# A change to a kernel

A Trainium2 kernel in Tile. Each change is traced through the code before it is run; then its result is given, and at the end why.

## The inputs

From the reference program:

~~~python
D_MODEL = 1024
BATCH = 1
SEQ = 512
DEPTH = 1
SB_HEADS = 8
SB_HEAD_DIM = 64
SB_WIDTH = SB_HEADS * SB_HEAD_DIM
SB_BLOCK = 128
GLA_HEADS = 4
GLA_DK = 64
GLA_DV = 128
GLA_KW = GLA_HEADS * GLA_DK
GLA_VW = GLA_HEADS * GLA_DV
GLA_RANK = 16
GLA_TAU = 16.0
GLA_CHUNK = 64
D_FF = 2816
CONV_WIDTH = 3
EPS = 1e-6
IN_SIZES = (SB_WIDTH, SB_WIDTH, SB_WIDTH,
            GLA_KW, GLA_KW, GLA_VW, GLA_VW,
            GLA_RANK,
            D_MODEL, D_MODEL)
IN_TOTAL = sum(IN_SIZES)
DEPTH_2 = 2
N_MIXERS = 2
N_A_LAYERS = (DEPTH_2 + 1) // 2
N_B_LAYERS = DEPTH_2 // 2
CHUNK = 128
GATE_WIDTH = D_MODEL
GATE_GROUPS = 8
GATE_GROUP_DIM = GATE_WIDTH // GATE_GROUPS
WINDOW_DILATIONS = ((128, 1), (512, 4), (2048, 16))
N_DIL_GROUPS = len(WINDOW_DILATIONS)
ATT_HEADS = 8
HEAD_DIM = 64
ATT_WIDTH = ATT_HEADS * HEAD_DIM
N_BUCKETS = 32
MAX_EXACT = N_BUCKETS // 2
REL_MAX_DISTANCE = max(w for w, _ in WINDOW_DILATIONS)
D_FF_2 = 4 * D_MODEL
NEG_INF = -1e30
def setup_inputs(seed=0):
    out = dict(first_inputs(seed))
    for name, value in second_inputs(seed + 1).items():
        if name != "x":
            out[name + "_2"] = value
    return out
def setup_inputs(seed=0):
    import zlib
    import numpy as np
    out = dict(_drawn_inputs(seed))
    spreads = {}
    factors = {'b_gate': 8.0,
     'b_alpha': 2.968,
     'gla_norm_g': 6.777,
     'norm_ffn_g': 3.176,
     'conv_b': 8.0,
     'a_ln_g_2': 2.889,
     'a_ln_b_2': 7.053}
    for name, (base, spread) in spreads.items():
        noise = np.random.default_rng([zlib.crc32(name.encode()), seed]).standard_normal(out[name].shape)
        drawn = base * np.exp(spread * noise) if base else spread * noise
        out[name] = __import__('jax').numpy.asarray(drawn.astype(out[name].dtype))
    for name, factor in factors.items():
        out[name] = (out[name] * factor).astype(out[name].dtype)
    return out
~~~

## The kernel

This version passes the check below. Parts that the changes do not touch are left out, as marked.

~~~python
import math
from contextlib import ExitStack
import concourse.bass as bass
import concourse.tile as tile
from concourse import mybir
from concourse.masks import make_identity
F32 = mybir.dt.float32
F32R = mybir.dt.float32r
BF16 = mybir.dt.bfloat16
ACTF = mybir.ActivationFunctionType
ALU = mybir.AluOpType
AX = mybir.AxisListType
PSUM = bass.MemoryType.PSUM
P = 128
EAGER = 1
DEPTH = 2
SBD = 2
PN = 2
SBE = 0
WARM = 10
ZB = 4
QB = 2
WB = 2
MB = 5
VAR = 1
D = 1024
KC = D // P
S = 512
NT = S // P
EPS = 1e-6
DFF = 2816
DFF2 = 4096
W_IN = 5136
O_SBQ, O_SBK, O_SBV = 0, 512, 1024
O_GQ, O_GK, O_GV, O_GR, O_GA, O_GSB, O_GGL = 1536, 1792, 2048, 2560, 3072, 3088, 4112
NEG = -1e30
VROWS = [
# ... lines 38 to 40 left out
FFN_PARTS = [(0, 10), (10, 12)]
def rev(ap):
    *head, (step, n) = ap.ap
    return bass.AP(ap.tensor, ap.offset + step * (n - 1), [*head, [-step, n]])
class Weights:
    def __init__(self, tc, ctx, raw_bufs=3, part_bufs=3):
        self.nc = tc.nc
        self.raw = ctx.enter_context(tc.tile_pool(name="wraw", bufs=raw_bufs))
        self.part = ctx.enter_context(tc.tile_pool(name="wpart", bufs=part_bufs))
# ... lines 50 to 54 left out
        self.tiles = {}
# ... lines 56 to 58 left out
    def add(self, name, pieces, k, cut):
        u = len(self.units)
        self.units.append((name, pieces, k))
        for j in range(2):
            self.halves.append((name, u, k, cut, j))
    def _dma(self, u, between=None):
        name, pieces, k = self.units[u]
        if between:
            (k0, kn, c0, cn, ap), = pieces
            pieces = [(k0, kn, c0 + 128 * i, 128, ap[:, :, 128 * i : 128 * i + 128]) for i in range(2)]
        t = self.raw.tile([P, 2048], F32, tag="wr", name="wr")
        v = t[:, : k * 256].rearrange("p (k c) -> p k c", k=k)
        for i, (k0, kn, c0, cn, ap) in enumerate(pieces):
            self.nc.sync.dma_start(out=v[:, k0 : k0 + kn, c0 : c0 + cn], in_=ap)
            if between:
                between(i)
        self.tiles[u] = v
    def _split(self, i):
# ... lines 77 to 89 left out
        hi = self.part.tile([P, 1024], F32R, tag="wh", name="wh")
        lo = self.part.tile([P, 1024], F32R, tag="wl", name="wl")
# ... lines 92 to 98 left out
    def presplit(self, n):
        while self.ns < n:
            self._split(self.ns)
            self.ns += 1
    def warm(self, n_dma, between=None):
        while self.nd < min(n_dma, len(self.units)):
            self._dma(self.nd, between)
            self.nd += 1
    def take(self, name):
        i = self.pos
        self.pos += 1
        assert self.halves[i][0] == name, (self.halves[i][0], name)
        u = self.halves[i][1]
        while self.nd <= min(u + self.ahead_dma, len(self.units) - 1):
            self._dma(self.nd)
            self.nd += 1
        while self.ns <= min(i + self.ahead_split, len(self.halves) - 1):
            self._split(self.ns)
            self.ns += 1
        return self.parts.pop(i)
class Kernel:
    def __init__(self, ctx, tc, I, out, start="mix", stop=None):
        self.ctx, self.tc, self.nc, self.I, self.out = ctx, tc, tc.nc, I, out
        self.start, self.stop = start, stop
        nc = self.nc
        self.const = ctx.enter_context(tc.tile_pool(name="const", bufs=1))
        self.W = Weights(tc, ctx)
        self.xgp = ctx.enter_context(tc.tile_pool(name="xg", bufs=8))
        self.hp = ctx.enter_context(tc.tile_pool(name="h", bufs=1))
        self.nrm = None
        self.pd = ctx.enter_context(tc.tile_pool(name="pd", bufs=7-ZB, space=PSUM))
        self.pa = ctx.enter_context(tc.tile_pool(name="pa", bufs=4, space=PSUM))
        self.h = [self.hp.tile([P, S], F32, name=f"h{c}") for c in range(KC)]
        self.bg = []
        self.ident = self.const.tile([P, P], F32, name="ident")
        self.eps = self.const.tile([P, 1], F32, name="eps")
        nc.vector.memset(self.eps, EPS)
        self.ones = self.const.tile([P, P], F32, name="ones")
        nc.vector.memset(self.ones, 1.0)
        self.plan()
    def plan(self):
        I, W = self.I, self.W
        w_in = I["w_in"][0].rearrange("(k p) c -> p k c", p=P)
        def cols(ap, c0, n=256):
            return ap[:, :, c0 : c0 + n]
        def whole(name, ap, c0, cut="c"):
            W.add(name, [(0, KC, 0, 256, cols(ap, c0))], KC, cut)
        order = ["mix", "ffn", "gat", "mlp0", "dil", "mlp1"]
        on = set(order[order.index(self.start):])
        if "mix" in on:
            for j in range(2):
                whole("sbq", w_in, O_SBQ + 256 * j)
                whole("sbk", w_in, O_SBK + 256 * j)
                whole("sbv", w_in, O_SBV + 256 * j, "k")
            whole("gk", w_in, O_GK)
            whole("gq", w_in, O_GQ)
            for j in range(2):
                whole("gv", w_in, O_GV + 256 * j, "k")
            for j in range(2):
                whole("gr", w_in, O_GR + 256 * j)
            for j in range(4):
                whole("gsb", w_in, O_GSB + 256 * j)
            wbs = I["w_branch_sb"][0].rearrange("(k p) c -> p k c", p=P)
            wbg = I["w_branch_gla"][0].rearrange("(k p) c -> p k c", p=P)
            for j in range(4):
                whole("ggl", w_in, O_GGL + 256 * j)
                W.add("br", [(0, 4, 0, 256, cols(wbs, 256 * j)), (4, 4, 0, 256, cols(wbg, 256 * j))], KC, "c")
            wo = I["w_out"][0].rearrange("(k p) c -> p k c", p=P)
            for j in range(4):
                whole("wo", wo, 256 * j)
        def down(name, ap, k0, kn):
            w = ap.rearrange("(k p) c -> p k c", p=P)
            for j in range(4):
                for u in range(2):
                    k = kn // 2
                    a = w[:, k0 + k * u : k0 + k * (u + 1), 256 * j : 256 * j + 256]
                    W.add(name, [(0, k, 0, 256, a)], k, "c")
        if "ffn" in on:
            wi = I["w_ffn_in"][0].rearrange("(k p) c -> p k c", p=P)
            for c0, cn in FFN_PARTS:
                for j in range(cn // 2):
                    whole("fa", wi, (c0 + 2 * j) * P)
                    whole("fg", wi, DFF + (c0 + 2 * j) * P)
                down("fd", I["w_ffn_out"][0], c0, cn)
        if "gat" in on:
            wi = I["a_w_in_2"][0].rearrange("(k p) c -> p k c", p=P)
            for j in range(4):
                whole("av", wi, D + 256 * j, "k")
            for j in range(4):
                whole("au", wi, 256 * j)
            wo = I["a_w_out_2"][0].rearrange("(k p) c -> p k c", p=P)
            for j in range(4):
                whole("ao", wo, 256 * j)
        for l in range(2):
            if f"mlp{l}" in on:
                wu = I["w_up_2"][l].rearrange("(k p) c -> p k c", p=P)
                for part in range(2):
                    for j in range(8):
                        whole("mu", wu, 2048 * part + 256 * j)
                    if l == 1 and part == 1:
                        wd = I["w_down_2"][l].rearrange("(k p) c -> p k c", p=P)
# ... lines 200 to 204 left out
            if l == 0 and "dil" in on:
                wq = I["b_w_qkv_2"][0].rearrange("(k p) c -> p k c", p=P)
                for g in range(3):
                    for j in range(2):
                        whole("bv", wq, 3072 + 512 * g + 256 * j, "k")
                for j in range(4):
                    for g in range(3):
# ... lines 212 to 216 left out
    def load_consts(self):
        nc, I, const = self.nc, self.I, self.const
        if self.start != "mix":
            nc.scalar.dma_start(out=self.ident, in_=I["c_ident"])
        self.vec = const.tile([P, 100], F32, name="vec")
        self.cw = const.tile([P, 66], F32, name="cw")
        with self.tc.tile_pool(name="cst", bufs=1, side="right", reuse_waits="tile") as tp:
            rows = tp.tile([P, P], F32, name="rows")
# ... lines 225 to 232 left out
            rows2 = tp.tile([P, P], F32, name="rows2")
            nc.gpsimd.dma_start(out=rows2[:66, :], in_=I["conv_w"][0].rearrange("w (r p) -> (w r) p", p=P))
            ps = self.pa.tile([P, S], F32, tag="z", name="psv", bufs=ZB)
# ... lines 236 to 239 left out
        self.gfm = const.tile([P, KC], F32, name="gfm")
        f, m = self.vo["norm_final_g"], self.vo["mix_norm_g_2"]
        nc.vector.tensor_tensor(out=self.gfm, in0=self.vec[:, f : f + KC], in1=self.vec[:, m : m + KC], op=ALU.mult)
        self.identb = const.tile([P, P], BF16, name="identb")
        self.maskb = const.tile([P, P], BF16, name="maskb")
        self.gmask = const.tile([P, P], F32, name="gmask")
        with self.tc.tile_pool(name="cst2", bufs=1, side="right", reuse_waits="tile") as tp:
            t = tp.tile([P, 2 * P], F32, name="tri2")
# ... lines 248 to 251 left out
        self.gsel = const.tile([P, 16], F32, name="gsel")
# ... lines 253 to 255 left out
        self.bsel = const.tile([4, 4 * P], F32, name="bsel")
        nc.gpsimd.dma_start(out=self.bsel, in_=I["c_bsel"])
    def late_consts(self):
        with self.tc.issue_after(self.last_mm.ins):
            self.load_consts()
        yield
    def col(self, name, c):
        r = self.vo[name] + c
        return self.vec[:, r : r + 1]
    def bank(self):
        return self.pd.tile([P, S], F32, tag="d", name="dps")
    def pump(self, n=PN):
        for _ in range(n):
            while self.bg:
                try:
                    next(self.bg[0])
                    break
                except StopIteration:
                    self.bg.pop(0)
    def drain(self):
        while self.bg:
            self.pump()
    def mm3(self, ps, wh, wl, xh, xl, first, last):
        t = self.nc.tensor
        t.matmul(out=ps, lhsT=wh, rhs=xh, start=first, stop=False)
        t.matmul(out=ps, lhsT=wh, rhs=xl, start=False, stop=False)
        self.last_mm = t.matmul(out=ps, lhsT=wl, rhs=xh, start=False, stop=last)
    def dense_b(self, name, xs, evac):
        for i in range(2):
            wh, wl = self.W.take(name)
            ps = self.bank()
            for k in range(len(xs)):
                self.mm3(ps, wh[:, k, :], wl[:, k, :], xs[k][0], xs[k][1], k == 0, k == len(xs) - 1)
            evac(i, ps)
            self.pump()
    def mm3a(self, ps, xh, xl, wh, wl, first, last):
        t = self.nc.tensor
        t.matmul(out=ps, lhsT=xh, rhs=wh, start=first, stop=False, skip_group_check=True)
        t.matmul(out=ps, lhsT=xh, rhs=wl, start=False, stop=False, skip_group_check=True)
        t.matmul(out=ps, lhsT=xl, rhs=wh, start=False, stop=last, skip_group_check=True)
    def dense_a(self, name, xs, evac, tok=lambda a, n: a[:, n * P : (n + 1) * P]):
        banks = [self.bank() for _ in range(2)]
        views = [banks[n // 2][:, 256 * (n % 2) : 256 * (n % 2) + 256] for n in range(NT)]
        for j in range(2):
            wh, wl = self.W.take(name)
            for n in range(NT):
                for k in range(4):
                    kk = 4 * j + k
                    xh, xl = xs[kk]
                    self.mm3a(views[n], tok(xh, n), tok(xl, n), wh[:, k, :], wl[:, k, :], kk == 0 and n % 2 == 0, kk == KC - 1)
                if j == 1 and n % 2 == 1:
                    evac(n - 1, views[n - 1])
                    evac(n, views[n])
            self.pump()
    def split_ps(self, ps, hi, lo, scale=None):
        nc = self.nc
        if scale is None:
            a = nc.scalar.copy(out=hi, in_=ps)
            b = nc.vector.tensor_tensor(out=lo, in0=ps, in1=hi.bitcast(F32), op=ALU.subtract)
        else:
            a = nc.scalar.activation(out=hi, in_=ps, func=ACTF.Identity, scale=scale)
            b = nc.vector.scalar_tensor_tensor(out=lo, in0=ps, scalar=scale, in1=hi.bitcast(F32), op0=ALU.mult, op1=ALU.subtract)
        return a, b
    def xg_tiles(self):
        xh = [self.xgp.tile([P, S], F32R, tag="xh", name="xh") for _ in range(KC)]
        xl = [self.xgp.tile([P, S], F32R, tag="xl", name="xl") for _ in range(KC)]
        return list(zip(xh, xl))
    STAGES = ["mix", "ffn", "gat", "mlp0", "dil", "mlp1"]
    def run_stage(self, stage):
        if stage != "mix" and stage == self.start:
            self.load_consts()
            for _ in self.load_h():
                pass
            n = Norm(self, stage)
            for c in range(KC):
                n.chunk(c)
            self.norm = n.finish()
        getattr(self, {"mix": "mixing", "ffn": "ffn", "gat": "gating", "mlp0": "mlp", "dil": "dilated", "mlp1": "mlp"}[stage])(*([1] if stage == "mlp1" else []))
    def norm_x(self):
        nc, I = self.nc, self.I
        x = I["x"][0].rearrange("(t p) d -> p t d", p=P)
        xs = self.xg_tiles()
        rb = self.xrp.tile([P, S], F32, name="xrb")
        rcol = self.xrp.tile([P, NT], F32, name="xrcol")
        with self.tc.tile_pool(name="p0", bufs=1, side="right", reuse_waits="tile") as tp:
            xt = tp.tile([P, NT, D], F32, name="xt")
            g8 = tp.tile([KC, P], F32, name="g8")
            gc = tp.tile([P, KC], F32, name="gc")
            nc.sync.dma_start(out=g8, in_=I["norm_mix_g"][0].rearrange("(r p) -> r p", p=P))
            nc.sync.dma_start(out=xt[:, :, 0:256], in_=x[:, :, 0:256])
            nc.scalar.preload_act_table_set("sqrt_and_others")
            self.W.warm(1, lambda i: [nc.sync.dma_start(out=xt[:, :, 256 * b : 256 * b + 256], in_=x[:, :, 256 * b : 256 * b + 256]) for b in range(1, 4)] if i == 0 else None)
            warm = tp.tile([P, S], BF16, name="warm")
            nc.vector.memset(warm, 0.0)
# ... lines 350 to 353 left out
            pg = self.pa.tile([P, S], F32, tag="o", name="pg", bufs=1)
# ... lines 355 to 357 left out
            for c in range(KC):
                if c < 4 or c == 7:
                    ps = self.pa.tile([P, S], F32, tag="z", name="px", bufs=ZB)
                elif c < 6:
                    ps = self.bank()
                else:
                    ps = self.pa.tile([P, S], F32, tag="o", name="px", bufs=1)
                for t in range(NT):
                    nc.tensor.transpose(ps[:, t * P : (t + 1) * P], xt[:, t, c * P : (c + 1) * P], self.ident)
                a, b = self.split_ps(ps, xs[c][0], xs[c][1], gc[:, c : c + 1])
                xps.append(ps)
                if c == 1 or c == KC - 1:
                    after = ExitStack()
                    after.enter_context(self.tc.issue_after(a.ins))
# ... lines 372 to 377 left out
            ss = tp.tile([P, NT], F32, name="ss")
            with after:
# ... lines 380 to 382 left out
                for t in range(NT):
                    junk = tp.tile([P, D], F32, tag="junk", name="junk", bufs=2)
                    nc.scalar.activation(out=junk, in_=xt[:, t, :], func=ACTF.Square, accum_out=ss[:, t : t + 1])
            root = nc.scalar.activation(out=ss, in_=ss, func=ACTF.Sqrt, scale=1.0 / D, bias=self.eps)
            with self.tc.issue_after(root.ins):
                nc.scalar.preload_act_table_set("natural_log_exp_and_others")
            nc.vector.reciprocal(out=rcol, in_=ss)
            ps = self.pa.tile([P, S], F32, tag="o", name="prb", bufs=1)
            for t in range(NT):
                dg = tp.tile([P, P], F32, tag="dg", name="dg", bufs=2)
                nc.vector.tensor_scalar(out=dg, in0=self.ident, scalar1=rcol[:, t : t + 1], scalar2=None, op0=ALU.mult)
                nc.tensor.matmul(out=ps[:, t * P : (t + 1) * P], lhsT=self.ones, rhs=dg, start=True, stop=True)
            nc.scalar.copy(out=rb, in_=ps)
        self.rb, self.rcol = rb, rcol
        return xs
    def load_h(self):
        nc = self.nc
        x = self.I["x"][0].rearrange("(t p) d -> p t d", p=P)
        with self.tc.tile_pool(name="lh", bufs=4) as tp:
            xt = []
            for t in range(NT):
                a = tp.tile([P, D], F32, tag="xr", name="xr")
                nc.gpsimd.dma_start(out=a, in_=x[:, t, :])
                xt.append(a)
            for c in range(KC):
                ps = self.pa.tile([P, S], F32, tag="z", name="psx", bufs=ZB)
# ... lines 409 to 412 left out
    def mixing(self):
        nc, tc, I = self.nc, self.tc, self.I
        ctx = ExitStack()
        with ctx:
            self.xrp = ctx.enter_context(tc.tile_pool(name="xrp", bufs=1, side="right", reuse_waits="tile"))
            xs = self.norm_x()
            keep = ctx.enter_context(tc.tile_pool(name="mixk", bufs=1, side="right", reuse_waits="tile"))
            osb = [(keep.tile([P, S], F32R, name=f"osh{j}"), keep.tile([P, S], F32R, name=f"osl{j}")) for j in range(4)]
            ctx2 = ExitStack()
            with ctx2:
                g = ctx2.enter_context(tc.tile_pool(name="mixg", bufs=1, reuse_waits="tile"))
                gq = [g.tile([P, S], F32, name=f"gq{j}") for j in range(2)]
                gk = [g.tile([P, S], F32, name=f"gk{j}") for j in range(2)]
                gv = [g.tile([P, S], F32, name=f"gv{n}") for n in range(NT)]
                ga = g.tile([32, S], F32, name="ga")
                with tc.tile_pool(name="sb", bufs=1, reuse_waits="tile") as sb:
                    self.sb_phase(xs, sb, osb, gq, gk, gv, ga)
                self.gates = ctx.enter_context(tc.tile_pool(name="gates", bufs=1, side="right", reuse_waits="tile"))
                keep2 = ctx.enter_context(tc.tile_pool(name="mixo", bufs=1, side="right", reuse_waits="tile"))
                ogl = [(keep2.tile([P, S], F32R, name=f"ogh{j}"), keep2.tile([P, S], F32R, name=f"ogl{j}")) for j in range(4)]
                with tc.tile_pool(name="glat", bufs=1, reuse_waits="tile") as gt:
                    self.gla_phase(xs, gt, gq, gk, gv, ga, ogl)
            self.branches(xs, osb, ogl)
    def sb_phase(self, xs, sb, osb, gq, gk, gv, ga):
        nc = self.nc
        self.onesr = sb.tile([P, S], F32, name="onesr")
        nc.gpsimd.memset(self.onesr, 1.0)
        def project(j):
            qs = [sb.tile([P, 2, S], F32R, tag="qs", name="qs", bufs=QB) for _ in range(2)]
            kh = [sb.tile([P, 2, S], F32R, tag="kh", name="kh", bufs=QB) for _ in range(2)]
            kl = [sb.tile([P, 2, S], F32R, tag="kl", name="kl", bufs=QB) for _ in range(2)]
            v = [sb.tile([P, 256], F32, tag=f"v{n}", name="v", bufs=2) for n in range(NT)]
            halves = [slice(0, 64), slice(64, P)]
            def evac_q(i, ps):
                t = sb.tile([P, S], F32, tag="qk", name="q", bufs=2)
                self.scaled(t, ps, 0.125)
                for e, rows in enumerate(halves):
                    hi = qs[i][rows, e, :]
                    nc.scalar.copy(out=hi, in_=t[rows, :])
                    nc.vector.tensor_tensor(out=qs[i][halves[1 - e], e, :], in0=t[rows, :], in1=hi.bitcast(F32), op=ALU.subtract)
            def evac_k(i, ps):
                t = sb.tile([P, S], F32, tag="qk", name="k", bufs=2)
                self.scaled(t, ps)
                for e, rows in enumerate(halves):
                    hi = kh[i][rows, e, :]
                    lo = kl[i][rows, e, :]
                    nc.scalar.copy(out=hi, in_=t[rows, :])
                    nc.vector.tensor_tensor(out=lo, in0=t[rows, :], in1=hi.bitcast(F32), op=ALU.subtract)
                    nc.scalar.copy(out=kh[i][halves[1 - e], e, :], in_=t[rows, :])
                    nc.gpsimd.tensor_copy(out=kl[i][halves[1 - e], e, :], in_=lo)
            self.dense_b("sbq", xs, evac_q)
            self.dense_b("sbk", xs, evac_k)
            self.dense_a("sbv", xs, lambda n, ps: nc.scalar.activation(out=v[n], in_=ps, func=ACTF.Copy, scale=self.rcol[:, n : n + 1]))
            for i in range(2):
                self.bg.append(self.sb_pair(sb, qs[i], kh[i], kl[i], v, i, osb[2 * j + i]))
        self.bg.append(self.late_consts())
        project(0)
        project(1)
        self.alpha_in(xs, sb, ga)
        self.dense_b("gk", xs, lambda i, ps: self.scaled(gk[i], ps))
        self.dense_b("gq", xs, lambda i, ps: self.scaled(gq[i], ps, 0.125))
        for j in range(2):
            self.dense_a("gv", xs, lambda n, ps: nc.scalar.activation(out=gv[n][:, 256 * j : 256 * j + 256], in_=ps, func=ACTF.Copy, scale=self.rcol[:, n : n + 1]))
        self.drain()
    def scaled(self, out, ps, by=1.0):
        nc, rb = self.nc, self.rb
        rb = rb[: ps.shape[0], :]
        if by == 1.0:
            nc.vector.tensor_tensor(out=out, in0=ps, in1=rb, op=ALU.mult)
        else:
            nc.vector.scalar_tensor_tensor(out=out, in0=ps, scalar=by, in1=rb, op0=ALU.mult, op1=ALU.mult)
    def alpha_in(self, xs, sb, ga):
        nc = self.nc
        raw = sb.tile([P, KC, 16], F32, name="war")
        nc.gpsimd.dma_start(out=raw, in_=self.I["w_in"][0].rearrange("(k p) c -> p k c", p=P)[:, :, O_GA : O_GA + 16])
        w = sb.tile([P, KC, 32], F32R, name="wa")
        nc.vector.tensor_copy(out=w[:, :, 0:16], in_=raw)
        nc.vector.tensor_tensor(out=w[:, :, 16:32], in0=raw, in1=w[:, :, 0:16].bitcast(F32), op=ALU.subtract)
        ps = self.bank()
        for k in range(KC):
            nc.tensor.matmul(out=ps[:32, :], lhsT=w[:, k, :], rhs=xs[k][0], start=k == 0, stop=False)
            nc.tensor.matmul(out=ps[:32, :], lhsT=w[:, k, :], rhs=xs[k][1], start=False, stop=k == KC - 1)
        self.scaled(ga, ps[:32, :])
    def softplus(self, m, x):
        nc = self.nc
        nc.scalar.activation(out=m, in_=m, func=ACTF.Exp)
        nc.scalar.activation(out=m, in_=m, func=ACTF.Ln, bias=1.0)
        nc.vector.tensor_tensor(out=m, in0=x, in1=m, op=ALU.max)
    def sb_pair(self, sb, qs, kh, kl, v, i, dst):
        nc = self.nc
        wt = [sb.tile([P, NT, S], F32, tag="wt", name="wt", bufs=WB) for _ in range(2)]
        def weights(t, e):
            n = P * (t + 1)
            z = self.pa.tile([P, S], F32, tag="z", name="z", bufs=ZB)[:, :n]
            q = qs[:, e, t * P : t * P + P]
            nc.tensor.matmul(out=z, lhsT=q, rhs=kh[:, e, :n], start=True, stop=False)
            nc.tensor.matmul(out=z, lhsT=q, rhs=kl[:, e, :n], start=False, stop=False)
            nc.tensor.matmul(out=z[:, n - P :], lhsT=self.identb, rhs=self.maskb, start=False, stop=True)
            m = sb.tile([P, S], F32, tag="m", name="m", bufs=MB)[:, :n]
            if e < VAR:
                nc.scalar.activation(out=m, in_=z, func=ACTF.Abs)
                nc.scalar.activation(out=m, in_=m, func=ACTF.Exp, scale=-1.0)
                nc.scalar.activation(out=m, in_=m, func=ACTF.Ln, bias=1.0)
                nc.vector.scalar_tensor_tensor(out=m, in0=z, scalar=0.0, in1=m, op0=ALU.max, op1=ALU.add)
            else:
                nc.vector.tensor_scalar(out=m, in0=z, scalar1=40.0, scalar2=None, op0=ALU.min)
                self.softplus(m, z)
            nc.vector.tensor_tensor_scan(out=rev(m), data0=self.onesr[:, :n], data1=rev(m), initial=0.0, op0=ALU.mult, op1=ALU.add)
            nc.vector.tensor_tensor(out=m, in0=z, in1=m, op=ALU.subtract)
            nc.scalar.activation(out=m, in_=m, func=ACTF.Exp)
            return m
        def turn(t, e, m):
            pt = self.pa.tile([P, S], F32, tag="z", name="pt", bufs=ZB)
            for c in range(t + 1):
                nc.tensor.transpose(pt[:, c * P : c * P + P], m[:, c * P : c * P + P], self.ident)
            nc.scalar.copy(out=wt[e][:, : t + 1, t * P : t * P + P], in_=pt[:, : P * (t + 1)].rearrange("p (c t) -> p c t", t=P))
        todo = []
        for t in range(NT):
            for e in range(2):
                todo.append((t, e, weights(t, e)))
                if len(todo) > SBD:
                    turn(*todo.pop(0))
                yield
        for a in todo:
            turn(*a)
        po = self.pa.tile([P, S], F32, tag="o", name="po", bufs=1)
        for c in range(NT):
            for e in range(2):
                hc = 128 * i + 64 * e
                nc.tensor.matmul(out=po[64 * e : 64 * e + 64, P * c :], lhsT=v[c][:, hc : hc + 64], rhs=wt[e][:, c, P * c :], start=c == 0, stop=c == NT - 1)
        self.split_ps(po, *dst)
        yield
    def gla_phase(self, xs, gt, gq, gk, gv, ga, ogl):
        nc = self.nc
        gr = [gt.tile([P, S], F32, name=f"gr{j}") for j in range(4)]
        self.bg.append(self.gla(gt, gq, gk, gv, gr, ga, ogl))
        for j in range(2):
            self.dense_b("gr", xs, lambda i, ps: self.scaled(gr[2 * j + i], ps))
        self.gsb = []
        for j in range(4):
            def evac(i, ps):
                t = self.gates.tile([P, S], F32, tag="gsb", name="gsb", bufs=8)
                self.scaled(t, ps)
                self.gsb.append(t)
            self.dense_b("gsb", xs, evac)
        self.drain()
    def gla(self, gt, gq, gk, gv, gr, ga, ogl):
        nc = self.nc
        wu = gt.tile([32, 256], F32, name="wu")
        smask = gt.tile([P, S], F32, name="smask")
# ... lines 563 to 567 left out
        for p in range(2):
            ps = self.pa.tile([P, S], F32, tag="z", name="pa", bufs=ZB)
            nc.tensor.matmul(out=ps, lhsT=wu[:, p * P : (p + 1) * P], rhs=ga, start=True, stop=True)
            u = gt.tile([P, S], F32, tag="u", name="u", bufs=2)
            m = gt.tile([P, S], F32, tag="m", name="m", bufs=2)
# ... lines 573 to 575 left out
            cum = gt.tile([P, S], F32, tag="cum", name="cum", bufs=1)
# ... lines 577 to 579 left out
            diff = gt.tile([P, S], F32, tag="u", name="diff", bufs=2)
            nc.vector.tensor_tensor(out=diff.rearrange("p (n c) -> p n c", c=64), in0=cv, in1=last.broadcast_to([P, 8, 64]), op=ALU.subtract)
            d = gt.tile([P, 8], F32, name=f"dec{p}")
            nc.scalar.activation(out=d, in_=cv[:, :, 63], func=ACTF.Exp, scale=-1.0 / 16)
            dec.append(d)
            yield
            ki = gt.tile([P, S], F32, name=f"ki{p}")
            eq = gt.tile([P, S], F32, tag="m", name="eq", bufs=2)
            nc.scalar.activation(out=diff, in_=diff, func=ACTF.Exp, scale=1.0 / 16)
            nc.vector.tensor_tensor(out=diff, in0=diff, in1=gk[p], op=ALU.mult)
            nc.scalar.activation(out=ki, in_=cum, func=ACTF.Exp, scale=1.0 / 16)
            nc.vector.tensor_tensor(out=ki, in0=ki, in1=gk[p], op=ALU.mult)
            nc.scalar.activation(out=eq, in_=cum, func=ACTF.Exp, scale=-1.0 / 16)
            nc.vector.tensor_tensor(out=gq[p], in0=gq[p], in1=eq, op=ALU.mult)
            pt = self.pa.tile([P, S], F32, tag="z", name="pt", bufs=ZB)
            for n in range(NT):
                nc.tensor.transpose(pt[:, n * P : (n + 1) * P], diff[:, n * P : (n + 1) * P], self.ident)
            ket = gt.tile([P, S], F32, tag="ket", name="ket", bufs=1)
            nc.scalar.copy(out=ket, in_=pt)
            yield
            states = gt.tile([P, 7, P], F32, name=f"st{p}")
            pds = [self.pa.tile([P, S], F32, tag="z", name="pds", bufs=ZB) for _ in range(2)]
            for c in range(7):
# ... lines 603 to 614 left out
                else:
                    nc.vector.scalar_tensor_tensor(out=states[:, c, :], in0=states[:, c - 1, :], scalar=d[:, c : c + 1], in1=src, op0=ALU.mult, op1=ALU.add)
            st.append((ki, states))
            yield
        os_ = []
        pss = self.pa.tile([P, S], F32, tag="o", name="pss", bufs=1)
        def inner(h):
            p, rows = h // 2, slice(64 * (h % 2), 64 * (h % 2) + 64)
            ki = st[p][0]
            pt = self.pa.tile([P, S], F32, tag="z", name="patt", bufs=ZB)
            for n in range(NT):
                sl = slice(n * P, (n + 1) * P)
                nc.tensor.matmul(out=pt[:, sl], lhsT=ki[rows, sl], rhs=gq[p][rows, sl], start=True, stop=True)
            att = gt.tile([P, S], F32, tag="m", name="att", bufs=2)
            nc.vector.tensor_tensor(
                out=att.rearrange("p (n c) -> p n c", n=NT), in0=pt.rearrange("p (n c) -> p n c", n=NT),
                in1=self.gmask[:, None, :].broadcast_to([P, NT, P]), op=ALU.mult)
            return att
        def outer(h, att):
            p, rows = h // 2, slice(64 * (h % 2), 64 * (h % 2) + 64)
            states = st[p][1]
            po = self.pa.tile([P, S], F32, tag="z", name="pog", bufs=ZB)
# ... lines 637 to 643 left out
            sq = gt.tile([P, S], F32, tag="u", name="sq", bufs=2)
            nc.scalar.copy(out=o, in_=po)
            nc.scalar.activation(out=sq, in_=po, func=ACTF.Square)
            nc.tensor.matmul(out=pss[:4, :], lhsT=self.gsel[:, 4 * h : 4 * h + 4], rhs=sq, start=h == 0, stop=h == 3)
            os_.append(o)
        att = inner(0)
        for h in range(4):
# ... lines 651 to 655 left out
        rs = gt.tile([P, S], F32, tag="cum", name="rs", bufs=1)[:4, :]
# ... lines 657 to 659 left out
        for h in range(4):
            sg = gt.tile([P, S], F32, tag="u", name="sg", bufs=2)
            nc.scalar.activation(out=sg, in_=gr[h], func=ACTF.Sigmoid)
            nc.gpsimd.tensor_tensor(out=gr[h], in0=gr[h], in1=sg, op=ALU.mult)
        for h in range(4):
            ps = self.pa.tile([P, S], F32, tag="z", name="prs", bufs=ZB)
# ... lines 666 to 672 left out
    def branches(self, xs, osb, ogl):
        nc, tc = self.nc, self.tc
        ctx = ExitStack()
        with ctx:
            yp = ctx.enter_context(tc.tile_pool(name="yp", bufs=1, side="right", reuse_waits="tile"))
            tp = ctx.enter_context(tc.tile_pool(name="ytp", bufs=1, side="right", reuse_waits="tile"))
            ys = []
            for j in range(4):
                gg = []
                def evac(i, ps):
                    t = tp.tile([P, S], F32, tag="ggl", name="ggl", bufs=4)
                    self.scaled(t, ps)
                    nc.scalar.activation(out=t, in_=t, func=ACTF.Sigmoid, bias=self.col("b_gate", 8 + 2 * j + i))
                    gg.append(t)
                    g = self.gsb[2 * j + i]
                    nc.scalar.activation(out=g, in_=g, func=ACTF.Sigmoid, bias=self.col("b_gate", 2 * j + i))
                self.dense_b("ggl", xs, evac)
                for i in range(2):
# ... lines 691 to 701 left out
                    yh = yp.tile([P, S], F32R, name=f"yh{2 * j + i}")
                    yl = yp.tile([P, S], F32R, name=f"yl{2 * j + i}")
# ... lines 704 to 710 left out
                def evac(i, ps):
                    c = 2 * j + i
                    nc.vector.tensor_tensor(out=self.h[c], in0=self.h[c], in1=ps, op=ALU.add)
                    norm.chunk(c)
# ... lines 715 to 729 left out
    def ffn(self):
        nc, tc = self.nc, self.tc
        xs, rb = self.norm.xs, self.norm.rb
        ctx = ExitStack()
        with ctx:
            hid = ctx.enter_context(tc.tile_pool(name="hid", bufs=1, reuse_waits="tile"))
            tp = ctx.enter_context(tc.tile_pool(name="ft", bufs=1, reuse_waits="tile"))
            at = [tp.tile([P, S + 2], F32, name=f"a{i}") for i in range(2)]
# ... lines 738 to 740 left out
            for part, (c0, cn) in enumerate(FFN_PARTS):
                hs = []
                for j in range(cn // 2):
                    gl = []
                    def evac_a(i, ps):
                        ch = c0 + 2 * j + i
                        a = at[i]
                        w = lambda t: self.cw[:, 22 * t + ch : 22 * t + ch + 1]
                        nc.vector.tensor_tensor(out=a[:, 2:], in0=ps, in1=rb, op=ALU.mult)
                        c = tp.tile([P, S], F32, tag="c", name="c", bufs=4)
                        nc.vector.tensor_scalar(out=c, in0=a[:, 2:], scalar1=w(2), scalar2=self.col("conv_b", ch), op0=ALU.mult, op1=ALU.add)
                        nc.vector.scalar_tensor_tensor(out=c, in0=a[:, 1 : S + 1], scalar=w(1), in1=c, op0=ALU.mult, op1=ALU.add)
                        nc.vector.scalar_tensor_tensor(out=c, in0=a[:, 0:S], scalar=w(0), in1=c, op0=ALU.mult, op1=ALU.add)
                        nc.scalar.activation(out=c, in_=c, func=ACTF.Gelu_apprx_tanh)
                        gl.append(c)
                    def evac_g(i, ps):
                        c = gl[i]
                        nc.vector.tensor_tensor(out=c, in0=c, in1=ps, op=ALU.mult)
                        hh = hid.tile([P, S], F32R, tag="hh", name="hh", bufs=12)
                        hl = hid.tile([P, S], F32R, tag="hl", name="hl", bufs=12)
                        nc.scalar.copy(out=hh, in_=c)
                        nc.vector.tensor_tensor(out=hl, in0=c, in1=hh.bitcast(F32), op=ALU.subtract)
                        hs.append((hh, hl))
# ... lines 764 to 767 left out
                def evac(c, ps):
                    t = tp.tile([P, S], F32, tag="t", name="t", bufs=2)
                    nc.vector.tensor_tensor(out=t, in0=ps, in1=rb, op=ALU.mult)
                    if part == 0:
                        nc.gpsimd.tensor_tensor(out=self.h[c], in0=self.h[c], in1=t, op=ALU.add)
                    else:
                        nc.vector.tensor_tensor(out=self.h[c], in0=self.h[c], in1=t, op=ALU.add)
                        norm.chunk(c)
                self.down("fd", hs, evac)
            self.norm = norm.finish()
    def gating(self):
        nc, tc, I = self.nc, self.tc, self.I
        nm = self.norm
        xs, rt, rf, rcol = nm.xs, nm.rb, nm.rf, nm.rcol
        ctx = ExitStack()
        with ctx:
            gp = ctx.enter_context(tc.tile_pool(name="gp", bufs=1, reuse_waits="tile"))
            v = [gp.tile([P, D], F32, name=f"v{n}") for n in range(NT)]
            u = [gp.tile([P, S], F32, name=f"u{g}") for g in range(8)]
            lg = gp.tile([P, D], F32, name="lg")
            lb = gp.tile([P, D], F32, name="lb")
            bs = gp.tile([P, D], F32, name="bs")
            ws = gp.tile([P, D], F32, name="ws")
            wt = gp.tile([P, D], F32, name="wt")
            st = gp.tile([P, NT, 4, 6], F32, name="st")
            mv = gp.tile([P, NT, 2], F32, name="mv")
            rs = gp.tile([P, NT], F32, name="rs")
# ... lines 795 to 801 left out
            def setup():
                for b in range(2):
                    ps = self.pa.tile([P, S], F32, tag="z", name="pw", bufs=ZB)
                    for g in range(4):
                        nc.tensor.transpose(ps[:, g * P : (g + 1) * P], ws[:, (4 * b + g) * P : (4 * b + g + 1) * P], self.ident)
                    nc.vector.tensor_copy(out=wt[:, 512 * b : 512 * b + 512], in_=ps)
                    yield
                for c in range(KC):
                    nc.vector.scalar_tensor_tensor(out=self.h[c], in0=self.h[c], scalar=self.col("norm_final_g", c), in1=rf, op0=ALU.mult, op1=ALU.mult)
                    if c % 2:
                        yield
            self.bg.append(setup())
            for j in range(4):
                def evac(n, ps):
                    d = v[n][:, 256 * j : 256 * j + 256]
                    nc.scalar.activation(out=d, in_=ps, func=ACTF.Gelu, scale=rcol[:, n : n + 1])
                    nc.vector.bn_stats(out=st[:, n, j, :], in_=d)
                self.dense_a("av", xs, evac)
            ys = []
            def mix():
# ... lines 822 to 831 left out
                for g in range(8):
                    while len(done) <= g:
                        yield
                    ps = self.pa.tile([P, S], F32, tag="z", name="pm", bufs=ZB)
                    for n in range(NT):
                        nc.tensor.matmul(out=ps[:, n * P : (n + 1) * P], lhsT=v[n][:, g * P : (g + 1) * P], rhs=wt[:, g * P : (g + 1) * P], start=True, stop=True)
                    t = gp.tile([P, S], F32, tag="t", name="t", bufs=2)
# ... lines 839 to 842 left out
                    yh = gp.tile([P, S], F32R, name=f"yh{g}")
                    yl = gp.tile([P, S], F32R, name=f"yl{g}")
# ... lines 845 to 851 left out
                def evac(i, ps):
                    d = u[2 * j + i]
                    nc.vector.tensor_tensor(out=d, in0=ps, in1=rt, op=ALU.mult)
                    nc.scalar.activation(out=d, in_=d, func=ACTF.Gelu)
                    done.append(d)
# ... lines 857 to 860 left out
                def evac(i, ps):
                    c = 2 * j + i
                    nc.vector.tensor_tensor(out=self.h[c], in0=self.h[c], in1=ps, op=ALU.add)
                    norm.chunk(c)
                self.dense_b("ao", ys, evac)
            self.norm = norm.finish()
    def mlp(self, layer=0):
        nc, tc = self.nc, self.tc
        xs, rb = self.norm.xs, self.norm.rb
        ctx = ExitStack()
        with ctx:
            hid = ctx.enter_context(tc.tile_pool(name="mhid", bufs=1, reuse_waits="tile"))
            tp = ctx.enter_context(tc.tile_pool(name="mt", bufs=1, reuse_waits="tile"))
# ... lines 874 to 878 left out
            if layer == 1:
                rc2 = self.norm.diag([rb2[:, n * P : (n + 1) * P] for n in range(NT)])
                ht = [tp.tile([P, D], F32, name=f"ht{n}") for n in range(NT)]
                gb = tp.tile([P, D], F32, name="gb")
                nc.gpsimd.dma_start(out=gb, in_=self.I["final_norm_g_2"][None, :].broadcast_to([P, D]))
            for part in range(2):
# ... lines 885 to 887 left out
                for j in range(8):
                    def evac_u(i, ps):
                        c = tp.tile([P, S], F32, tag="c", name="c", bufs=3)
                        nc.scalar.activation(out=c, in_=ps, func=ACTF.Relu)
                        nc.vector.tensor_tensor(out=c, in0=c, in1=c, op=ALU.mult)
                        hh = hid.tile([P, S], F32R, tag="hh", name="hh", bufs=16)
                        hl = hid.tile([P, S], F32R, tag="hl", name="hl", bufs=16)
                        nc.scalar.copy(out=hh, in_=c)
                        nc.vector.tensor_tensor(out=hl, in0=c, in1=hh.bitcast(F32), op=ALU.subtract)
                        hs.append((hh, hl))
# ... lines 898 to 904 left out
                def evac(c, ps):
                    t = tp.tile([P, S], F32, tag="t", name="t", bufs=2)
                    nc.vector.tensor_tensor(out=t, in0=ps, in1=rb2, op=ALU.mult)
                    if part == 0:
                        nc.gpsimd.tensor_tensor(out=self.h[c], in0=self.h[c], in1=t, op=ALU.add)
                    else:
                        nc.vector.tensor_tensor(out=self.h[c], in0=self.h[c], in1=t, op=ALU.add)
                        norm.chunk(c)
                self.down("md", hs, evac)
            self.norm = norm.finish()
    def h_tokens(self, ht):
        nc = self.nc
        for c in range(KC):
            ps = self.pa.tile([P, S], F32, tag="z", name="pht", bufs=ZB)
            for n in range(NT):
                nc.tensor.transpose(ps[:, n * P : (n + 1) * P], self.h[c][:, n * P : (n + 1) * P], self.ident)
            for n in range(NT):
                nc.scalar.copy(out=ht[n][:, c * P : (c + 1) * P], in_=ps[:, n * P : (n + 1) * P])
            yield
    def last(self, tp, hs, ht, rc2, gb):
        nc = self.nc
        out = self.out.rearrange("(n p) d -> p n d", p=P)
        ss = tp.tile([P, NT, 4], F32, name="ss")
        sr = tp.tile([P, NT], F32, name="sr")
        for j in range(4):
            if j % 2:
                banks = [self.bank() for _ in range(3)] + [self.pa.tile([P, S], F32, tag="o", name="lps", bufs=1)]
            else:
                banks = [self.pa.tile([P, S], F32, tag="z", name="lps", bufs=ZB) for _ in range(NT)]
            for q in range(4):
                wh, wl = self.W.take("ma")
                for n in range(NT):
# ... lines 937 to 944 left out
                    sq = tp.tile([P, S], F32, tag="c", name="sq", bufs=3)
# ... lines 946 to 956 left out
    def bias_vectors(self):
        nc, tc, I = self.nc, self.tc, self.I
        dp = self.ctx.enter_context(tc.tile_pool(name="dram", bufs=1, space=bass.MemoryType.DRAM))
        self.d0 = dp.tile([8, 32, 384], F32, name="d0")
        self.d12 = dp.tile([8, P, 512], F32, name="d12")
        with tc.tile_pool(name="bv", bufs=1, side="right", reuse_waits="tile") as tp:
            oh = tp.tile([33, 896], F32, name="oh")
            rb = tp.tile([33, 24], F32, name="rbias")
# ... lines 965 to 967 left out
            v = tp.tile([8, 896], F32, name="bvec")
            for c0, cn, g in ((0, 384, 0), (384, 256, 1), (640, 256, 2)):
                ps = self.pa.tile([P, S], F32, tag="z", name="pbv", bufs=ZB)
# ... lines 971 to 974 left out
    def dilated(self):
        nc, tc = self.nc, self.tc
        nm = self.norm
        xs, rb = nm.xs, nm.rb
# ... lines 979 to 981 left out
        with ctx:
            dp = ctx.enter_context(tc.tile_pool(name="dil", bufs=1, reuse_waits="tile"))
            v = [[dp.tile([P, S], F32, name=f"v{g}_{n}") for n in range(NT)] for g in range(3)]
            os_ = [(dp.tile([P, S], F32R, name=f"oh{j}"), dp.tile([P, S], F32R, name=f"ol{j}")) for j in range(4)]
            by_block = lambda a, n: a[:, n * P : (n + 1) * P]
            by_res = lambda a, n: a.rearrange("p (m r) -> p r m", r=4)[:, n, :]
            hot = dp.tile([P, 32], BF16, name="hot")
            neg = dp.tile([P, P], BF16, name="neg")
# ... lines 990 to 996 left out
                    def evac(n, ps):
                        nc.scalar.activation(out=v[g][n][:, 256 * j : 256 * j + 256], in_=ps, func=ACTF.Copy, scale=rc[:, n : n + 1])
                    self.dense_a("bv", xs, evac, by_block if g == 0 else by_res)
            for j in range(4):
                q, k = [], []
                for g in range(3):
                    def evac(i, ps):
                        t = dp.tile([P, S], F32, tag="qk", name="qk", bufs=10)
                        if i == 0:
                            nc.vector.scalar_tensor_tensor(out=t, in0=ps, scalar=0.125, in1=rb, op0=ALU.mult, op1=ALU.mult)
                            q.append(t)
                        else:
                            nc.vector.tensor_tensor(out=t, in0=ps, in1=rb, op=ALU.mult)
                            k.append(t)
# ... lines 1011 to 1017 left out
                def evac(i, ps):
                    c = 2 * j + i
                    nc.vector.tensor_tensor(out=self.h[c], in0=self.h[c], in1=ps, op=ALU.add)
                    norm.chunk(c)
                self.dense_b("bo", os_, evac)
            self.norm = norm.finish()
    def dil_pair(self, dp, j, q, k, v, dst, hot, neg):
        nc = self.nc
        bias = []
        for e in range(2):
            h = 2 * j + e
            b = dp.tile([P, 516], F32, tag="bias", name="bias", bufs=4)
# ... lines 1030 to 1037 left out
        po = self.pa.tile([P, S], F32, tag="o", name="po", bufs=1)
        pta = [dp.tile([P, 2, 4, P], F32, tag="pta", name="pta", bufs=3) for _ in range(2)]
        def logits(r, e):
# ... lines 1041 to 1043 left out
            ps = self.pa.tile([P, S], F32, tag="z", name="ps", bufs=ZB)
# ... lines 1045 to 1051 left out
            t = dp.tile([P, S], F32, tag="t", name="t", bufs=4)
            mn = dp.tile([P, 4], F32, tag="mn", name="mn", bufs=6)
# ... lines 1054 to 1063 left out
        def values(r, e, t):
# ... lines 1065 to 1067 left out
            pt = self.pa.tile([P, S], F32, tag="z", name="pt", bufs=ZB)
            for i in range(4):
                nc.tensor.transpose(pt[:, i * P : (i + 1) * P], t[:, i * P : (i + 1) * P], self.ident)
            ptb = dp.tile([P, 256], F32, tag="ptb", name="ptb", bufs=4)
# ... lines 1072 to 1096 left out
class Norm:
    def __init__(self, K, layer):
        self.K, self.layer = K, layer
        if K.nrm is None:
            K.nrm = K.ctx.enter_context(K.tc.tile_pool(name="nrm", bufs=1, reuse_waits="tile"))
        self.xs = K.xg_tiles()
        self.acc = K.nrm.tile([P, S], F32, tag="acc", name="acc", bufs=3)
        self.acc2 = K.nrm.tile([P, S], F32, tag="acc", name="acc2", bufs=3) if layer == "gat" else None
        self.n = 0
    def gain(self, c):
        K = self.K
        if self.layer == "ffn":
            return K.col("norm_ffn_g", c)
        if self.layer == "gat":
            return K.gfm[:, c : c + 1]
        if self.layer == "dil":
            return K.col("mix_norm_g_2", 8 + c)
        return K.col("mlp_norm_g_2", c if self.layer == "mlp0" else 8 + c)
    def chunk(self, c):
# ... lines 1116 to 1124 left out
        for acc, scale in accs:
            if self.n == 0:
                nc.scalar.activation(out=acc, in_=h, func=ACTF.Square, scale=scale)
            else:
                sq = K.nrm.tile([P, S], F32, tag="sq", name="sq", bufs=2)
# ... lines 1130 to 1132 left out
    def finish(self):
        K, nc = self.K, self.K.nc
        ps = K.pa.tile([P, S], F32, tag="o", name="pn", bufs=1)
# ... lines 1136 to 1140 left out
        else:
            ps2 = K.pa.tile([P, S], F32, tag="z", name="pn2", bufs=ZB)
# ... lines 1143 to 1156 left out
    def diag(self, views):
        K, nc = self.K, self.K.nc
        out = K.nrm.tile([P, NT], F32, tag="rcol", name="rcol", bufs=3)
        for i, v in enumerate(views):
            j = K.nrm.tile([P, P], F32, tag="dj", name="dj", bufs=2)
            nc.vector.tensor_tensor_reduce(out=j, in0=v, in1=K.ident, scale=1.0, scalar=0.0, op0=ALU.mult, op1=ALU.add, accum_out=out[:, i : i + 1])
        return out
# ... lines 1164 to 1173 left out
    def bucket(dist):
        nf = np.maximum(dist, 1).astype(np.float32)
        large = 16 + (np.log(nf / np.float32(16)) / np.float32(math.log(2048 / 16)) * np.float32(16)).astype(np.int32)
        return np.where(dist < 16, dist, np.minimum(large, 31))
    onehot = np.zeros((33, 896), np.float32)
    def put(col, valid, dist):
        onehot[np.where(valid, bucket(np.where(valid, dist, 0)), 32), col] = np.where(valid, 1.0, NEG)
# ... lines 1181 to 1188 left out
_INS = [
# ... lines 1190 to 1194 left out
def kernel(**inputs):
# ... lines 1196 to 1200 left out
    for name, a in [(n, inputs[n]) for n in _INS] + list(_consts().items()):
        a = np.ascontiguousarray(a)
        arrays[f"in_{name}_dram"] = a
        aps[name] = nc.dram_tensor(f"in_{name}_dram", a.shape, mybir.dt.from_np(a.dtype), kind="ExternalInput").ap()
    out = nc.dram_tensor("out_0_dram", (1, S, D), F32, kind="ExternalOutput").ap()
# ... lines 1206 to 1212 left out
~~~

## The check

Each version is built for the chip and then run in the instruction-level simulator with its race detector on. The run must end, and the outputs must be finite and agree with the reference within bounds. A version can fail by a data race, a semaphore race, a deadlock, NaN or inf, wrong values, a read of memory that it has not written, or a refusal by the build. The simulator fills memory that was never written with NaN and refuses most reads of bytes that still belong to an earlier tile. Tile gives a tile its slot at its first write; tiles of one tag take their slots in the order in which the code first writes them, while other ready work may be reordered; a deadlock over slots is found when the kernel is built.

## Change 1, to the kernel above

~~~diff
--- before.py
+++ after.py
@@ -18,7 +18,7 @@
 PN = 2
 SBE = 0
 WARM = 10
-ZB = 4
+ZB = 3
 QB = 2
 WB = 2
 MB = 5
@@ -356,9 +356,9 @@
             nc.vector.tensor_copy(out=gc, in_=pg[:, :KC])
             xps = []
             for c in range(KC):
-                if c < 4 or c == 7:
+                if c < ZB:
                     ps = self.pa.tile([P, S], F32, tag="z", name="px", bufs=ZB)
-                elif c < 6:
+                elif c < 7:
                     ps = self.bank()
                 else:
                     ps = self.pa.tile([P, S], F32, tag="o", name="px", bufs=1)
~~~

### Trace

1. The diff, hunk by hunk.
- Hunk 1: `ZB` goes from 4 to 3. Tag "z" of PSUM pool `pa` drops to 3 slots everywhere. Pool `pd` (`bufs=7-ZB`, tag "d") goes from 3 to 4 slots.
- Hunk 2: in `norm_x` the eight `px` tiles are reassigned. Before: c=0..3 and 7 on "z", c=4,5 on "d", c=6 on "o". After: c=0..2 on "z", c=3..6 on "d", c=7 on "o".

2. Do the banks still fit? Each tile is [128, 512] fp32, 2 KiB per partition, one bank. The Trainium skill, "PSUM — Partial Sum Buffer", gives 8 banks per partition. Before: d 3 + z 4 + o 1 = 8. After: d 4 + z 3 + o 1 = 8. Every printed "z" tile passes `bufs=ZB`, so the tag stays consistent. The total is unchanged.

3. The `norm_x` loop by hand. c=0,1,2 take z slots 0,1,2. c=3..6 take d slots 0..3. c=7 takes "o", whose earlier tenant is `pg`.
- `pg` is read by `nc.vector.tensor_copy(out=gc, in_=pg[:, :KC])`, which stands before the loop and needs no `px`. The slot is free for c=7.
- `xps.append(ps)` keeps all eight tiles. If later lines read them, all eight may have to be live together. After the change they occupy 3+4+1 = 8 distinct banks, so no `px` waits on another `px`. The old layout had five on four z slots.
- `prb` takes "o" after c=7. It waits for the readers of that tile, among them those in `split_ps`: a ScalarE activation and a VectorE op. `after` is opened again at `c == KC - 1` on `a.ins`, so the Square activations queue behind that activation. Chain: transposes c=7, split, squares, Sqrt, `rcol`, `dg`, `prb` matmul. This runs one way.
- Lines 350 to 353 (warm-up) and 372 to 382 are left out; the use of `xps` is not visible.

4. Do four d slots harm anything? `dense_b` holds one bank per trip and `dense_a` two. In `last`, odd j takes `self.bank()` three times plus "o", needing 3 of 4. More slots only remove waits.

5. `sb_pair` with three z slots. Is `z` held until `turn`? `weights` reads `z` last in `tensor_tensor(out=m, in0=z, in1=m, op=ALU.subtract)` and returns `m`, an SBUF tile. With SBD=2 the z-tag order is z(0,0), z(0,1), z(1,0), pt(0,0), z(1,1), pt(0,1), and so on. pt(0,0) is the fourth and waits for a release; the readers of z(0,0) depend only on earlier work. Each `pt` is freed by the `nc.scalar.copy` directly after it. No tile waits on a later-written one.

6. `gla`: `pds` asks for two z tiles at once, 2 ≤ 3. `inner` frees `patt` at its mask multiply. `pog` is read by the copy and the Square. The generators in `bg` run one at a time through `self.bg[0]`. `setup`, `h_tokens`, `load_h` and `values` use one z tile per trip. `logits` is partly left out, but its printed SBUF tile `t` is what `values` receives.

7. `last`, even j: `banks = [self.pa.tile([P, S], F32, tag="z", name="lps", bufs=ZB) for _ in range(NT)]` with NT = 512/128 = 4. That is four tiles of a tag that now has three slots. Are they live together? The loops are `for q in range(4)` outside, with `wh, wl = self.W.take("ma")`, and `for n in range(NT)` inside. The banks are made once per j, outside q, so each n's bank is visited on every q.
- j=0, q=0: n=0,1,2 take slots 0,1,2. n=3 needs a fourth slot and must wait for the release of one of the others.
- Those are released only after q=3 and their evacuation.
- Lines 937 to 944, the matmuls themselves, are left out; the argument uses the printed nest.

8. Could the scheduler defer n=3 until bank 0 is done? That would run q=0..3 for n=0..2 first. The weights of q=0 are still to be read by n=3, so they stay live. `Weights(tc, ctx)` uses `part_bufs=3`, so "wh" and "wl" have three slots each. They hold q=0,1,2, all with the n=3 reader pending. The split for q=3 needs a fourth slot, which frees only when n=3, q=0 runs. The cycle: bank 3's first write waits for bank 0's release, which waits for the q=3 matmuls, which wait for `wh` of q=3, which waits for the release of `wh` of q=0, which waits for bank 3's first write. Reordering cannot break it.

9. Weighing. Space holds at 8 banks, and the new `norm_x` assignment closes in step 3. The remaining fault is four simultaneously live "z" tiles in `last` at j=0 against three slots, closed into a cycle by the three weight slots. It holds on every schedule. A slot deadlock is found at build time, so it should come before any simulation. The expected outcome is a deadlock.

Verdict before the run: it deadlocks (chance of passing: 4 in 100).

### Result

The version deadlocked.

~~~text
DeadlockException: Deadlock detected!
Tile wr_13895 (needed by I-13896, InstDMACopy from kernel.py::72) is waiting for a slot of tag 'wr' (without tag= or offset=, a tile's tag is its name) of pool 'wraw' (bufs=3); all of that tag's slots are held by wr_13587, wr_13667, wr_13773.
Tile wh_13721 (needed by I-13723, InstTensorCopy from kernel.py::94) is waiting for a slot of tag 'wh' (without tag= or offset=, a tile's tag is its name) of pool 'wpart' (bufs=3); all of that tag's slots are held by wh_13589, wh_13625, wh_13669.
Tile lps_13666 (needed by I-13709, InstMatmult from kernel.py::293) is waiting for a slot of tag 'z' of pool 'pa' (bufs=3); all of that tag's slots are held by lps_13663, lps_13664, lps_13665.
If the tiles on a line above must be live at the same time, raise bufs= for their tag or give some of them another tag.
  line 1206, in kernel: with tile.TileContext(nc) as tc, ExitStack() as ctx:
~~~

## Trying a fix

Steps 7 and 8 found this fault. `lps_13666` is the fourth bank of even j, waiting on `lps_13663`, `lps_13664` and `lps_13665` in tag 'z' (bufs=3); `wh_13721` is the split blocked by three held 'wh' slots, and `wr_13895` the weight load queued behind it.

~~~diff
--- before.py
+++ after.py
@@ -929,7 +929,7 @@
         for j in range(4):
             if j % 2:
-                banks = [self.bank() for _ in range(3)] + [self.pa.tile([P, S], F32, tag="o", name="lps", bufs=1)]
+                banks = [self.bank() for _ in range(NT)]
             else:
-                banks = [self.pa.tile([P, S], F32, tag="z", name="lps", bufs=ZB) for _ in range(NT)]
+                banks = [self.pa.tile([P, S], F32, tag="z", name="lps", bufs=ZB) for _ in range(3)] + [self.pa.tile([P, S], F32, tag="o", name="lps", bufs=1)]
             for q in range(4):
                 wh, wl = self.W.take("ma")
~~~

Even j now takes three "z" slots and the "o" slot; odd j takes the four "d" slots that ZB = 3 provides. Each set of four fits, and the two sets are disjoint over the 8 banks. The "o" slot is now needed at j=0, so an earlier tenant must end first; the printed ones do. A left-out line of `last` that takes a PSUM tile could still clash, but the patch adds no bank, so passing is likely. Chance of passing: 91 in 100.

The patched version passed the check.

The run confirms that four banks per j fit without a cycle and that the change passes with `ZB = 3` and the new `norm_x` split; the patched version was not run on a chip. The patch cures the fault for the check and keeps the change. It gives up the later need of "o", now wanted at j=0. That the `wr_13895` load is "queued behind it" guesses at the left-out `_split`. The printed code shows no other place to mend.

## Why change 1 failed

Tiles of one tag that must be live together need as many slots as there are tiles. The rule comes from the checker's own hint, to raise `bufs=` or give some of the tiles another tag. Before the change, `ZB = 4` equalled NT = 4, so each bank of an even j had its own "z" slot. The slot that the change moved from "z" to "d" had to be followed by the bank lists of `last`.

On a chip. The build stops while the instructions are being ordered, so no program exists and nothing reaches a chip.

The trace in hindsight. The outcome came by the right cause, in steps 7 and 8. Both rested on the left-out matmuls of `last`, and the message settles that doubt. Step 4 holds: a fourth "d" slot adds no wait, and the patched version uses it for an odd j. Step 3 rested on the unseen use of `xps`, and step 6 on left-out parts of `gla` and `logits`; the patched version keeps three "z" slots there and passes, which bears both out for the check. The "wr" wait was not foreseen.

To carry over. When the slot count of a shared pool tag is lowered, find every place where several tiles of that tag may be live at once, whether they are made in a list or one by one, and compare their number with the new count. Check what keeps them live together; here it is an enclosing loop over a limited stream of weight tiles.
